# A change to a kernel

A Trainium2 kernel in Tile. Each change is traced through the code before it is run; then its result is given, and at the end why.

## The inputs

From the reference program:

~~~python
D_MODEL = 1024
BATCH = 1
SEQ = 256
DEPTH = 2
N_A_LAYERS = (DEPTH + 1) // 2
N_B_LAYERS = DEPTH - N_A_LAYERS
HEAD_DIM = 64
N_HEADS = D_MODEL // HEAD_DIM
N_KV = 4
GQA_R = N_HEADS // N_KV
KV_DIM = N_KV * HEAD_DIM
NUM_BUCKETS = 32
MAX_DISTANCE = 2048
CMP_BLOCK = 32
CMP_STRIDE = 16
CMP_HIDDEN = 256
SEL_BLOCK = 64
SEL_TOPN = 8
SEL_Q_CHUNK = 16
FORCE_BONUS = 100.0
WIN = 256
BAND_BLOCK = 128
DILATIONS = ((128, 1), (512, 4), (2048, 16))
N_DIL = len(DILATIONS)
FFN_HIDDEN = -(-8 * D_MODEL // (3 * 256)) * 256
RMS_EPS = 1e-6
NEG_INF = -1e30
A_IN_DIM = D_MODEL + 6 * KV_DIM + 3 * N_HEADS
B_Q_DIM = N_DIL * D_MODEL
SHARED_KV_DIM = N_DIL * 2 * KV_DIM
DEPTH_2 = 1
CHUNK = 64
Q_BLOCK = 128
A_HEADS = 8
A_HEAD_DIM = 64
A_WIDTH = A_HEADS * A_HEAD_DIM
IDX_HEADS = 4
IDX_DIM = 64
TOPK_MAX = 256
REL_BUCKETS = 32
REL_MAX_DIST = 128
SSM_GROUPS = 16
SSM_GROUP_CH = 16
SSM_WIDTH = SSM_GROUPS * SSM_GROUP_CH
SSM_STATE = 64
DT_MIN = 0.001
DT_MAX = 0.1
MEM_TOKENS = 256
def setup_inputs(seed=0):
    out = dict(first_inputs(seed))
    for name, value in second_inputs(seed + 1).items():
        if name != "x":
            out[name + "_2"] = value
    return out
def setup_inputs(seed=0):
    import zlib
    import numpy as np
    out = dict(_drawn_inputs(seed))
    spreads = {}
    factors = {'a_b_gate': 2.858,
     'a_pe_k': 4.849,
     'kv_norm': 2.996,
     'ffn1_norm_2': 4.311,
     'mix_norm_2': 3.569,
     'a_q_gain_2': 8.0,
     'a_k_gain_2': 8.0,
     'ssm_lambda_re_2': 64.0,
     'ssm_lambda_im_2': 27.008,
     'ssm_log_dt_2': 29.76,
     'ssm_b_re_2': 38.496,
     'ssm_b_im_2': 37.824,
     'ssm_c_re_2': 39.936,
     'ssm_c_im_2': 36.856,
     'mem_norm_2': 8.0,
     'm_q_gain_2': 8.0,
     'm_k_gain_2': 8.0,
     'ffn2_norm_2': 7.12,
     'final_norm_2': 7.801,
     'rel_bias_2': 3.456}
    for name, (base, spread) in spreads.items():
        noise = np.random.default_rng([zlib.crc32(name.encode()), seed]).standard_normal(out[name].shape)
        drawn = base * np.exp(spread * noise) if base else spread * noise
        out[name] = __import__('jax').numpy.asarray(drawn.astype(out[name].dtype))
    for name, factor in factors.items():
        out[name] = (out[name] * factor).astype(out[name].dtype)
    return out
~~~

## The kernel

This version passes the check below. Parts that the changes do not touch are left out, as marked.

~~~python
import itertools
import math
from contextlib import ExitStack
import numpy as np
import concourse.bass as bass
import concourse.tile as tile
from concourse import mybir
from concourse.bass import ds, ts
F32 = mybir.dt.float32
F32R = mybir.dt.float32r
AF = mybir.ActivationFunctionType
ALU = mybir.AluOpType
AX = mybir.AxisListType
PSUM = bass.MemoryType.PSUM
P = 128
S = 256
D = 1024
KD = D // P
FF = 2816
KF = FF // P
EPS = 1e-6
BIG = 1e30
AHEAD = 400
BEHIND = 100
WARM = 12
NU = 384
GAINS = [
# ... lines 28 to 45 left out
VOFF, NVEC = _layout()
COFF = {}
# ... lines 48 to 51 left out
NCON = _n
def _bucket_causal(d):
    if d < 16:
        return d
    k = 0
    while k < 15 and d ** 16 >= 16 ** 16 * 2 ** (7 * (k + 1)):
        k += 1
    return 16 + k
def _bucket_both(r):
    n = abs(r)
    if n < 8:
        b = n
    else:
        k = 0
        while k < 7 and n * n >= 64 * 2 ** (k + 1):
            k += 1
        b = 8 + k
    return b + (16 if r > 0 else 0)
def _shape_consts():
# ... lines 71 to 77 left out
        for qb in range(2):
# ... lines 79 to 93 left out
    return con, oh.reshape(32, 2 * NU), um.reshape(16, 4 * NU)
def blocks(t):
    return t.rearrange("p (b q) -> p b q", b=2)
def flipped(t):
    return blocks(t)[:, :, ::-1]
class Builder:
    def __init__(self, ctx, tc, A):
        self.ctx, self.tc, self.nc, self.A = ctx, tc, tc.nc, A
        nc = self.nc
        e = ctx.enter_context
        self.cpool = e(tc.tile_pool(name="const", bufs=1))
        self.xpool = e(tc.tile_pool(name="xres", bufs=1))
        self.pad(e(tc.tile_pool(name="pad0", bufs=1)), 192)
        self.xs_pool = e(tc.tile_pool(name="xsplit", bufs=2))
        self.pad(e(tc.tile_pool(name="pad1", bufs=1)), 320)
        self.raw = e(tc.tile_pool(name="raw", bufs=4))
        self.wsp = e(tc.tile_pool(name="wsplit", bufs=4))
        self.tmp = e(tc.tile_pool(name="tmp", bufs=2))
        self.mm = e(tc.tile_pool(name="mm", bufs=2, space=PSUM))
        self.sc = e(tc.tile_pool(name="sc", bufs=2, space=PSUM))
        self.tr = e(tc.tile_pool(name="tr", bufs=2, space=PSUM))
        self.ov = e(tc.tile_pool(name="ov", bufs=2, space=PSUM))
        self.uid = 0
        self.turn = 0
        self.wide = True
        self.vec = self.cpool.tile([P, NVEC], F32, name="vec")
        self.gains = self.cpool.tile([P, KD * len(GAINS)], F32, name="gains")
        nc.scalar.dma_start(self.gains, A["vec"][:, :KD * len(GAINS)])
        self.con = self.cpool.tile([P, NCON], F32, name="con")
        self.ident = self.con[:, COFF["ident"]:COFF["ident"] + P]
        self.ones = self.cpool.tile([P, P], F32, name="ones")
        nc.vector.memset(self.ones, 1.0)
        self.mhalf = self.cpool.tile([P, 16], F32, name="mhalf")
        nc.gpsimd.memset(self.mhalf, -0.5)
        for _ in range(WARM):
            nc.tensor.matmul(self.bank("mm")[:, :P], self.ones, self.ones, start=True, stop=True)
    def rest(self):
        self.nc.sync.dma_start(self.con, self.A["con"])
        self.nc.sync.dma_start(self.vec, self.A["vec"])
    def pad(self, pool, nbytes):
        self.nc.gpsimd.memset(pool.tile([P, nbytes // 4], F32, name="pad"), 0.0)
    def n(self, s):
        self.uid += 1
        return f"{s}_{self.uid}"
    def v(self, name, w):
        o = VOFF[name]
        return self.vec[:, o:o + w]
    def load(self, w, r0, kb, c0, cols, dst=None):
        nc = self.nc
        t = self.raw.tile([P, 8 * 256], F32, tag="raw", name=self.n("raw"))
        v = t[:, :kb * cols].rearrange("p (k c) -> p k c", c=cols)
        nc.sync.dma_start(v, w[r0:r0 + kb * P, c0:c0 + cols].rearrange("(k p) c -> p k c", p=P))
        return v
    def split(self, v, kb, cols):
        nc = self.nc
        h = self.wsp.tile([P, 1024], F32R, tag="wh", name=self.n("wh"))
        l = self.wsp.tile([P, 1024], F32R, tag="wl", name=self.n("wl"))
        hv = h[:, :kb * cols].rearrange("p (k c) -> p k c", c=cols)
        lv = l[:, :kb * cols].rearrange("p (k c) -> p k c", c=cols)
        nc.scalar.activation(hv, v, AF.Copy)
        nc.vector.tensor_tensor(lv, v, hv.bitcast(F32), ALU.subtract)
        return [(hv[:, k], lv[:, k]) for k in range(kb)]
    def units(self, w, K, c0, cols=256, step=8):
        kbs = [min(8, K // P - k) for k in range(0, K // P, 8)]
        raws, r0 = [], 0
        for kb in kbs:
            raws.append((self.load(w, r0, kb, c0, cols), kb))
            r0 += kb * P
        g = P
        while 2 * g <= cols and 2 * g * kbs[0] <= 1024:
            g *= 2
        for c in range(0, cols, g):
            hl = [u for v, kb in raws for k in range(0, kb, step) for u in self.split(v[:, k:min(k + step, kb), c:c + g], min(step, kb - k), g)]
            for i in range(0, g, P):
                yield [(h[:, i:i + P], l[:, i:i + P]) for h, l in hl]
    def ahead(self, units):
        first = next(units)
        return itertools.chain([first], units)
    def wide_units(self, w, K, c0, cols):
        res = []
        n = 1024 // cols
        for k0 in range(0, K // P, 2 * n):
            kb = min(2 * n, K // P - k0)
            v = self.load(w, k0 * P, kb, c0, cols)
            for k in range(0, kb, n):
                m = min(n, kb - k)
                res += self.split(v[:, k:k + m, :], m, cols)
        return res
    def mm3(self, ps, pairs):
        nc = self.nc
        n = len(pairs)
        for i, ((sh, sl), (mh, ml)) in enumerate(pairs):
            nc.tensor.matmul(ps, sh, mh, start=(i == 0), stop=False)
            nc.tensor.matmul(ps, sh, ml, start=False, stop=False)
            nc.tensor.matmul(ps, sl, mh, start=False, stop=(i == n - 1))
    def bank(self, tag):
        return getattr(self, tag).tile([P, 512], F32, tag=tag, name=self.n(tag))
    def take(self):
        tag = "mm"
        if self.wide:
            tag = ("mm", "sc", "tr", "mm", "sc", "tr", "ov")[self.turn % 7]
            self.turn += 1
        return self.bank(tag)
    def proj(self, unit, X):
        o = self.take()[:, :S]
        self.mm3(o, list(zip(unit, X)))
        return o
    def proj_tok(self, wide, X, tb, cols):
        o = self.take()[:, :cols]
        sl = slice(tb * P, tb * P + P)
        self.mm3(o, [((xh[:, sl], xl[:, sl]), w) for (xh, xl), w in zip(X, wide)])
        return o
    def split_act(self, src, name, k, pool=None, flip=False):
        nc = self.nc
        src = flipped(src) if flip else blocks(src)
        pool, pre = (pool, name) if pool else (self.xs_pool, "x")
        h = pool.tile([P, S], F32R, tag=f"{pre}h{k}", name=self.n(name + "h"))
        l = pool.tile([P, S], F32R, tag=f"{pre}l{k}", name=self.n(name + "l"))
        h3, l3 = blocks(h), blocks(l)
        nc.scalar.activation(h3, src, AF.Copy)
        nc.vector.tensor_tensor(l3, src, h3.bitcast(F32), ALU.subtract)
        return h, l
    def gain(self, name, k):
        return self.gains[:, VOFF[name] + k:VOFF[name] + k + 1]
    def gsplit(self, x, g, k):
        nc = self.nc
        h = self.xs_pool.tile([P, S], F32R, tag=f"xh{k}", name=self.n("xh"))
        l = self.xs_pool.tile([P, S], F32R, tag=f"xl{k}", name=self.n("xl"))
        nc.scalar.activation(h, x, AF.Copy, scale=g)
        nc.vector.scalar_tensor_tensor(l, x, g, h.bitcast(F32), ALU.mult, ALU.subtract)
        return h, l
    def sq_begin(self):
        return self.tmp.tile([P, 2, S], F32, tag="sqacc", name=self.n("sqacc"), bufs=1)
    def sq_add(self, acc, x, k, scale=1.0):
        nc = self.nc
        if k == 0:
            nc.scalar.activation(acc[:, 0], x, AF.Square, scale=scale)
        elif k == KD - 1:
            nc.scalar.activation(acc[:, 1], x, AF.Square, scale=scale)
        else:
            s = self.tmp.tile([P, S], F32, tag="sq", name=self.n("sq"), bufs=3)
            nc.scalar.activation(s, x, AF.Square, scale=scale)
            nc.gpsimd.tensor_tensor(acc[:, 0], acc[:, 0], s, ALU.add)
    def sq_sum(self, ps, acc):
        for tb in range(2):
            for i in range(2):
                self.nc.tensor.matmul(ps[:, tb:tb + 1], acc[:, i, tb * P:tb * P + P], self.ones[:, 0:1], start=(i == 0), stop=(i == 1))
    def rms(self, ss):
        nc = self.nc
        v = self.tmp.tile([P, 2], F32, tag="rv", name=self.n("rv"))
        nc.vector.tensor_scalar(v, ss, 1.0 / D, EPS, ALU.mult, ALU.add)
        r = self.tmp.tile([P, 2], F32, tag="rr", name=self.n("rr"), bufs=4)
        nc.gpsimd.tensor_tensor(r, v, self.mhalf[:, 0:2], ALU.pow)
        return r
    def rows(self, r):
        ps = self.bank("ov")[:, :S]
        for tb in range(2):
            self.nc.tensor.matmul(ps[:, tb * P:tb * P + P], r[:, tb:tb + 1].to_broadcast([P, P]), self.ident, start=True, stop=True)
        return ps
    def rows_kept(self, r):
        R = self.tmp.tile([P, S], F32, tag="R", name=self.n("R"))
        self.nc.vector.tensor_copy(R, self.rows(r))
        return R
    def rstd(self, acc):
        ps = self.bank("ov")
        self.sq_sum(ps, acc)
        r = self.rms(ps[:, 0:2])
        return self.rows_kept(r), r
    def norm_all(self, xs, gains):
        acc = self.sq_begin()
        X = [[] for _ in gains]
        with self.tc.high_priority(offset=AHEAD):
            for k in range(KD):
                for i, g in enumerate(gains):
                    X[i].append(self.gsplit(xs[k], self.gain(g, k), k))
            for k in range(KD):
                self.sq_add(acc, xs[k], k)
            R, r = self.rstd(acc)
        return X, R, r
    def norm_twice(self, pool, xs, first, second):
        nc = self.nc
        gg = pool.tile([P, KD], F32, name="gg")
        o1, o2 = VOFF[first], VOFF[second]
        nc.vector.tensor_tensor(gg, self.gains[:, o1:o1 + KD], self.gains[:, o2:o2 + KD], ALU.mult)
        acc, acc2 = self.sq_begin(), pool.tile([P, 2, S], F32, name="sqacc2")
        X = []
        with self.tc.high_priority(offset=AHEAD):
# ... lines 281 to 287 left out
            ss2 = pool.tile([P, 2], F32, name="ss2")
# ... lines 289 to 294 left out
            R = self.rows_kept(r2)
        self.scale(xs, first, self.rows(r1))
        return X, R
    def ffn(self, xs, gain, w_up, w_down, factor, between=None, after=None, skew=0):
        nc, tc = self.nc, self.tc
        with tc.tile_pool(name=self.n("hid"), bufs=1) as hp:
            if skew:
                self.pad(hp, skew)
            if after:
                X, R = self.norm_twice(hp, xs, after, gain)
            else:
                (X,), R, _ = self.norm_all(xs, [gain])
            H = []
            for mp in range(KF // 2):
# ... lines 309 to 312 left out
                for c in range(2):
# ... lines 314 to 316 left out
                    a = hp.tile([P, S], F32, tag="fa", name=self.n("fa"), bufs=2)
                    nc.vector.tensor_tensor(a, pa, R, ALU.mult)
                    b = hp.tile([P, S], F32, tag="fb", name=self.n("fb"), bufs=2)
# ... lines 320 to 322 left out
                    h = hp.tile([P, S], F32R, name=self.n("hh"), tag=f"hh{k}")
                    l = hp.tile([P, S], F32R, name=self.n("hl"), tag=f"hl{k}")
# ... lines 325 to 328 left out
    def out_proj(self, xs, w, K, X, factor):
        nc = self.nc
        for mp in range(4):
            for c, u in enumerate(self.units(w, K, mp * 256)):
                ps = self.proj(u, X)
                m = 2 * mp + c
                nc.vector.scalar_tensor_tensor(xs[m], ps, float(factor), xs[m], ALU.mult, ALU.add)
    def bias_rows(self):
        nc, A = self.nc, self.A
        self.u1 = nc.dram_tensor("u1_scratch", (4, 16, NU), F32, kind="Internal").ap()
        self.u2 = nc.dram_tensor("u2_scratch", (8, NU), F32, kind="Internal").ap()
        with self.tc.tile_pool(name="biasb", bufs=1) as bp:
            oh = bp.tile([32, 2 * NU], F32, name="oh")
            nc.sync.dma_start(oh, A["oh"])
            um = bp.tile([16, 4 * NU], F32, name="um")
            nc.sync.dma_start(um, A["um"])
            rbt = bp.tile([32, 24], F32, name="rbt")
# ... lines 346 to 349 left out
            u = bp.tile([16, 4, NU], F32, name="u1")
# ... lines 351 to 355 left out
            u2 = bp.tile([8, NU], F32, name="u2")
            nc.vector.tensor_scalar(u2, ps2[:8, :NU], -1.0, None, ALU.mult)
            nc.scalar.dma_start(self.u2, u2)
    def bias_tile(self, pool, u, row0, heads, tag, bufs):
        t = pool.tile([P, heads, S], F32, tag=tag, name=self.n("bt"), bufs=bufs)
        src = bass.AP(u.tensor, row0 * NU, [[1, P], [NU, heads], [1, S]])
        self.nc.sync.dma_start(t, src)
        return t
    def pv_transposed(self, pt_pool, Pm, i, width=384):
        nc = self.nc
        ps = self.bank("tr")
        nc.tensor.transpose(ps[:, 0:128], Pm[:, 0:128], self.ident)
        nc.tensor.transpose(ps[:, 128:256], Pm[:, 128:256], self.ident)
        nc.tensor.transpose(ps[:, 256:384], Pm[:, 256:384], self.ident)
        pt = pt_pool.tile([P, width], F32, tag="pt", name=self.n("pt"), bufs=4)[:, :384]
        if i % 4 == 3:
            nc.vector.tensor_copy(pt, ps[:, :384])
        else:
            nc.scalar.activation(pt, ps[:, :384], AF.Copy)
        return pt
    def pv_mm(self, O, i, V, pt, start, stop):
        nc = self.nc
        o = O[64 * i:64 * i + 64]
        nc.tensor.matmul(o[:, 0:256], V[0], pt[:, 0:256], start=start, stop=False, skip_group_check=True)
        nc.tensor.matmul(o[:, 128:256], V[1], pt[:, 256:384], start=False, stop=stop, skip_group_check=True)
    def pv_pair(self, O, V, pts, start, stop):
        nc = self.nc
        for kb, (q0, q1, c0) in enumerate(((0, 256, 0), (128, 256, 256))):
            for i, pt in enumerate(pts):
                nc.tensor.matmul(O[64 * i:64 * i + 64, q0:q1], V[kb], pt[:, c0:c0 + q1 - q0], start=(start and kb == 0), stop=(stop and kb == 1), skip_group_check=True)
    def evac_k(self, dst, ps, R):
        self.nc.vector.tensor_tensor(dst, ps, R, ALU.mult)
    def key_parts(self, pool, ps, R, dst):
        nc = self.nc
        t = pool.tile([P, S], F32, tag="kt", name=self.n("kt"), bufs=2)
        nc.vector.tensor_tensor(t, ps, R, ALU.mult)
        t = blocks(t)
        for gp in range(2):
            h, o = slice(64 * gp, 64 * gp + 64), slice(64 - 64 * gp, 128 - 64 * gp)
            H, L = dst(gp)
            nc.scalar.activation(H[h], t[h], AF.Copy)
            nc.vector.tensor_tensor(L[h], t[h], H[h].bitcast(F32), ALU.subtract)
            nc.scalar.activation(H[o], t[h], AF.Copy)
            nc.gpsimd.tensor_tensor(L[o], t[h], H[h].bitcast(F32), ALU.subtract)
    def query_parts(self, pool, ps, Rn, tags):
        nc = self.nc
        t = pool.tile([P, S], F32, tag="kt", name=self.n("qt"), bufs=2)
        nc.vector.tensor_tensor(flipped(t), blocks(ps), blocks(Rn), ALU.mult)
        res = []
        for i, tag in enumerate(tags):
            h, o = slice(64 * i, 64 * i + 64), slice(64 - 64 * i, 128 - 64 * i)
            q = pool.tile([P, S], F32R, name=self.n("q"), tag=tag, bufs=1)
            nc.scalar.activation(q[h], t[h], AF.Copy)
            nc.vector.tensor_tensor(q[o], t[h], q[h].bitcast(F32), ALU.subtract)
            res.append(q)
        return res
    def nsa(self, xs, first):
        nc, tc, A = self.nc, self.tc, self.A
        w = A["a_w_in"]
        ukc = itertools.chain(*first)
        (X,), R, r = self.norm_all(xs, ["norm_mix0"])
        with tc.high_priority(offset=-BEHIND):
            self.bias_rows()
        with ExitStack() as es:
            ap = es.enter_context(tc.tile_pool(name="nsa", bufs=1))
            Rn = ap.tile([P, S], F32, name="Rn")
            nc.scalar.activation(Rn, R, AF.Copy, scale=-0.125)
            KH = [ap.tile([P, 2, 2, P], F32R, name=f"KH{g}") for g in range(4)]
            KL = [ap.tile([P, 2, 2, P], F32R, name=f"KL{g}") for g in range(4)]
            Kc = ap.tile([P, 4, 32], F32, name="Kcmp")
            nc.gpsimd.memset(Kc, 0.0)
            Vc = ap.tile([P, 4, 4, 64], F32, name="Vc")
            Vs = ap.tile([P, 2, 2, S], F32, name="Vsw")
            G = ap.tile([P, 2, 48], F32, name="gates")
            Gv = G.rearrange("p t (h b) -> p t h b", b=3)
            cm = self.con[:, COFF["cmask"]:COFF["cmask"] + 64].rearrange("p (t n) -> p t n", t=2)
            zos = [ap.tile([P, 2, 4, 32], F32, name=f"zo{i}") for i in range(2)]
            for zo in zos:
                nc.gpsimd.memset(zo, 0.0)
            cp = es.enter_context(tc.tile_pool(name="cmp", bufs=1))
            QP = {g: [] for g in range(4)}
            uq = {}
            def queries(k):
                g, j = divmod(k, 2)
                if j == 0:
                    uq[g] = self.units(w, D, g * 256)
                QP[g] += self.query_parts(ap, self.proj(next(uq[g]), X), Rn, [f"q{g % 2}_{2 * j + i}" for i in range(2)])
            def keys(br, units):
                for mt, u in enumerate(units):
                    self.key_parts(ap, self.proj(u, X), R, lambda gp: (KH[2 * mt + gp][:, :, br], KL[2 * mt + gp][:, :, br]))
            blks, kcs = [], []
            def windows(wi, units):
                nm = "kv"[wi]
                if wi == 0:
                    kcs.append(cp.tile([P, 2, 2, S], F32, name="kcv", tag="kcv"))
# ... lines 451 to 453 left out
                blk = cp.tile([P, 16, 60], F32, name="blk" + nm)
# ... lines 455 to 479 left out
            def hidden(hb, half):
                w1 = [self.load(A["a_w1_" + nm], 1024 * half, 8, 0, 256) for nm in ("k", "v")]
                for c in range(8 * half, 8 * half + 8):
                    for i in range(2):
                        nc.tensor.matmul(hb[64 * i:64 * i + 60, :256], blks[i][:, c, :], w1[i][:, c % 8, :], start=(c == 0), stop=(c == 15), skip_group_check=True)
            def compression(hb):
                h1 = cp.tile([P, 256], F32, name="h1")
# ... lines 487 to 493 left out
                for nm in ("k", "v"):
                    w2[nm] = cp.tile([P, 2, 2, 64], F32, name="w2" + nm)
# ... lines 496 to 498 left out
                h1t = cp.tile([P, 2, 60], F32, name="h1t")
# ... lines 500 to 504 left out
                h1r = cp.tile([P, 2, 4, 4, 32], F32, name="h1r", tag="kcv")
# ... lines 506 to 521 left out
            O = []
            def begin(g):
                st = {"T": self.bias_tile(ap, self.u1, g * 4, 4, "T", 2), "P": {}}
                for nm in ("mst", "den"):
                    st[nm] = ap.tile([P, 4, 2, 2], F32, name=self.n(nm), tag=nm, bufs=2)
                return st
            def scores(g, st, j):
                T, mst, den = st["T"], st["mst"], st["den"]
                for hh in (2 * j, 2 * j + 1):
                    pss = []
                    for qb in range(2):
                        ps = self.bank("sc")[:, :256 * (qb + 1)]
                        for i, K in enumerate((KH, KL)):
                            nc.tensor.matmul(ps, QP[g][hh][:, qb * P:qb * P + P], K[g][:, :qb + 1], start=(i == 0), stop=(i == 1))
                        pss.append(ps.rearrange("p (b r k) -> p b r k", r=2, k=P))
                    for br in range(2):
                        z = ap.tile([P, 384], F32, name=self.n("z"), tag="z", bufs=12)
                        st["P"][hh, br] = z
                        for qb in range(2):
                            nk = 128 * (qb + 1)
                            zz = z[:, 128 * qb:128 * qb + nk]
                            m = mst[:, hh, br, qb:qb + 1]
                            nc.vector.tensor_tensor_reduce(
                                zz.rearrange("p (b k) -> p b k", k=P), pss[qb][:, :, br], T[:, hh, S - nk:S].rearrange("p (b k) -> p b k", k=P),
                                1.0, 3e38, ALU.add, ALU.min, m)
                            nc.scalar.activation(zz, zz, AF.Exp, bias=m, scale=-1.0, accum_out=den[:, hh, br, qb:qb + 1])
            def compressed(g, st):
                T = st["T"]
                zc = ap.tile([P, 2, 4, 15], F32, name=self.n("zc"), tag="zc", bufs=2)
                nc.gpsimd.memset(zc[:, 0, :, 7:15], BIG)
                zo = zos[g % 2]
                bk = self.bank("ov")
                ps, zt = bk[:, 0:S], bk[:, S:2 * S]
                for hh in range(4):
                    nc.tensor.matmul(ps[32 * hh:32 * hh + 32], Kc[:, g], QP[g][hh].bitcast(F32), start=True, stop=True, tile_position=(0, 32 * hh))
                sc = ap.tile([P, S], F32, name=self.n("pc"), tag="pc", bufs=2)
# ... lines 558 to 563 left out
                mc = ap.tile([P, 2, 4], F32, name=self.n("mc"), tag="mc", bufs=2)
                nc.vector.tensor_reduce(mc, zc, AX.X, ALU.min)
                nc.gpsimd.tensor_tensor(zc, mc.unsqueeze(3).to_broadcast([P, 2, 4, 15]), zc, ALU.subtract)
                nc.scalar.activation(zc, zc, AF.Exp)
                nc.gpsimd.tensor_tensor(zc, zc, cm[:, :, 0:15].unsqueeze(2).to_broadcast([P, 2, 4, 15]), ALU.mult)
                nc.vector.tensor_reduce(mc, zc, AX.X, ALU.add)
                nc.vector.tensor_scalar(mc, mc, 1e-30, None, ALU.max)
                nc.vector.reciprocal(mc, mc)
                nc.vector.tensor_tensor(mc, mc, Gv[:, :, 4 * g:4 * g + 4, 0], ALU.mult)
                nc.gpsimd.tensor_tensor(zo[:, :, :, 0:15], zc, mc.unsqueeze(3).to_broadcast([P, 2, 4, 15]), ALU.mult)
                for qb in range(2):
                    nc.tensor.transpose(ps[:, qb * P:qb * P + P], zo[:, qb].rearrange("p h n -> p (h n)"), self.ident)
                pc = ap.tile([P, S], F32, name=self.n("pc"), tag="pc", bufs=2)
                nc.vector.tensor_copy(pc, ps)
                st["pc"] = pc
            def values(g, st, j):
                den = st["den"][:, 2 * j:2 * j + 2]
                nc.vector.reciprocal(den, den)
                nc.vector.tensor_tensor(den, den, Gv[:, :, 4 * g + 2 * j:4 * g + 2 * j + 2, 1:3].rearrange("p t h b -> p h b t"), ALU.mult)
                Op = self.bank("ov")[:, :S]
                ptss = []
                for br in range(2):
                    pts = []
                    for i in range(2):
                        z = st["P"][2 * j + i, br]
                        nc.vector.tensor_scalar(z[:, 0:128], z[:, 0:128], den[:, i, br, 0:1], None, ALU.mult)
                        nc.vector.tensor_scalar(z[:, 128:384], z[:, 128:384], den[:, i, br, 1:2], None, ALU.mult)
                        pts.append(self.pv_transposed(ap, z, br + 2 * i))
                    ptss.append(pts)
                for br in range(2):
                    self.pv_pair(Op, [Vs[:, br, tb, 64 * g:64 * g + 64] for tb in range(2)], ptss[br], br == 0, False)
                nc.tensor.matmul(Op, Vc[:, g, 2 * j:2 * j + 2, :].rearrange("p i d -> p (i d)"), st["pc"], start=False, stop=True, skip_group_check=True)
                O.append(self.split_act(Op, "o", 2 * g + j, flip=True))
            windows(0, ukc)
            windows(1, self.units(w, D, 1280))
            keys(0, self.units(w, D, 1536))
            queries(0)
            keys(1, self.units(w, D, 2048))
            self.wide = False
            st = [begin(0)]
            hb = self.bank("ov")
# ... lines 605 to 608 left out
            compression(hb)
            queries(1)
            compressed(0, st[0])
            scores(0, st[0], 1)
            queries(2)
            values_in(0)
            for k in range(8):
                g, j = divmod(k, 2)
                if k > 1:
                    if j == 0:
                        st.append(begin(g))
                    scores(g, st[g], j)
                if 1 < k < 7:
                    queries(k + 1)
                if k > 1 and j == 0:
                    compressed(g, st[g])
                if k:
                    values((k - 1) // 2, st[(k - 1) // 2], (k - 1) % 2)
            values(3, st[3], 1)
        self.wide = True
        self.out_proj(xs, A["a_w_out"], D, O, 1.0)
    def dilated(self, xs):
        nc, tc, A = self.nc, self.tc, self.A
        (XK, XQ), R, r = self.norm_all(xs, ["kv_norm", "norm_mix1"])
        with tc.tile_pool(name="dil", bufs=1) as ap:
            Rn = ap.tile([P, S], F32, name="Rn1")
            nc.scalar.activation(Rn, R, AF.Copy, scale=-0.125)
            KH = [[ap.tile([P, S], F32R, name=f"KH{d}{g}") for g in range(4)] for d in range(3)]
            KL = [[ap.tile([P, S], F32R, name=f"KL{d}{g}") for g in range(4)] for d in range(3)]
            V = ap.tile([P, 3, 2, S], F32, name="Vd")
            Q, O, Z = {}, [], {}
            def queries(g, d):
                for j, u in enumerate(self.units(A["b_w_q"], D, d * D + g * 256)):
                    for i, q in enumerate(self.query_parts(ap, self.proj(u, XQ), Rn, [f"q{g % 2}_{d}_{2 * j + i}" for i in range(2)])):
                        Q[d, 4 * g + 2 * j + i] = q
            T = {}
            def scores(h):
                g = h // 4
                if h % 2 == 0:
                    for d in range(3):
                        T[d] = self.bias_tile(ap, self.u1, (1 + d) * 16 + h, 2, "T", 6)
                mst = ap.tile([P, 3, 2], F32, name=self.n("mst"), tag="mst", bufs=4)
                den = ap.tile([P, 2, 3], F32, name=self.n("den"), tag="den", bufs=4)
                rden = ap.tile([P, 2], F32, name=self.n("rden"), tag="rden", bufs=4)
                zs = []
                for d in range(3):
                    z = ap.tile([P, 384], F32, name=self.n("z"), tag="z", bufs=9)
                    zs.append(z)
                    bk = self.bank("sc")
                    for qb in range(2):
                        ps = bk[:, qb * S:qb * S + S]
                        for i, K in enumerate((KH, KL)):
                            nc.tensor.matmul(ps, Q[d, h][:, qb * P:qb * P + P], K[d][g], start=(i == 0), stop=(i == 1))
                    for qb in range(2):
                        nk = 128 * (qb + 1)
                        nc.vector.tensor_tensor_reduce(
                            z[:, 128 * qb:128 * qb + nk], bk[:, qb * S:qb * S + nk], T[d][:, h % 2, S - nk:S], 1.0,
                            mst[:, d - 1, qb:qb + 1] if d else 3e38, ALU.add, ALU.min, mst[:, d, qb:qb + 1])
                for d in range(3):
                    for qb in range(2):
                        zz = zs[d][:, 128 * qb:128 * (2 * qb + 1)]
                        nc.scalar.activation(zz, zz, AF.Exp, bias=mst[:, 2, qb:qb + 1], scale=-1.0, accum_out=den[:, qb, d:d + 1])
                nc.vector.tensor_reduce(rden, den, AX.X, ALU.add)
                nc.vector.reciprocal(rden, rden)
                Z[h] = zs, rden
            def values(p):
                g = p // 2
                (z0, r0), (z1, r1) = Z.pop(2 * p), Z.pop(2 * p + 1)
                Op = self.bank("ov")[:, :S]
                def turned(d):
                    return [self.pv_transposed(ap, z[d], 0) for z in (z0, z1)]
                pts = turned(0)
                for d in range(3):
                    nxt = turned(d + 1) if d < 2 else None
                    self.pv_pair(Op, [V[:, d, tb, 64 * g:64 * g + 64] for tb in range(2)], pts, d == 0, d == 2)
                    pts = nxt
                ps = self.bank("tr")[:, :S]
                for tb in range(2):
                    for i, r in enumerate((r0, r1)):
                        nc.tensor.matmul(ps[64 * i:64 * i + 64, tb * P:tb * P + P], r[:, tb:tb + 1].to_broadcast([P, 64]), self.ident, start=True, stop=True, skip_group_check=True)
                Rd = ap.tile([P, S], F32, name=self.n("Rd"), tag="kt", bufs=2)
                nc.scalar.activation(Rd, ps, AF.Copy)
                o = ap.tile([P, S], F32, name=self.n("od"), tag="kt", bufs=2)
                nc.vector.tensor_tensor(o, Op, Rd, ALU.mult)
                O.append(self.split_act(o, "o", p, flip=True))
            for d in range(3):
                for mt, u in enumerate(self.units(A["kv_w"], D, d * 512)):
                    self.key_parts(ap, self.proj(u, XK), R, lambda gp: (blocks(KH[d][2 * mt + gp]), blocks(KL[d][2 * mt + gp])))
                wv = self.wide_units(A["kv_w"], D, d * 512 + 256, 256)
                for tb in range(2):
                    ps = self.proj_tok(wv, XK, tb, 256)
                    nc.vector.tensor_scalar(V[:, d, tb, :], ps, r[:, tb:tb + 1], None, ALU.mult)
            self.wide = False
            for d in range(3):
                queries(0, d)
            for h in range(16):
                scores(h)
                if h % 4 < 3 and h < 12:
                    queries(h // 4 + 1, h % 4)
                if h and h % 2 == 0:
                    values(h // 2 - 1)
            values(7)
        self.wide = True
        self.out_proj(xs, A["b_w_out"], D, O, 1.0)
    def final(self, xs, gain):
        acc = self.sq_begin()
        with self.tc.high_priority(offset=AHEAD):
            for k in range(KD):
                self.sq_add(acc, xs[k], k)
            ps = self.bank("ov")
            self.sq_sum(ps, acc)
            R = self.rows(self.rms(ps[:, 0:2]))
        self.scale(xs, gain, R)
    def scale(self, xs, gain, R):
        for k in range(KD):
            self.nc.vector.scalar_tensor_tensor(xs[k], xs[k], self.gain(gain, k), R, ALU.mult, ALU.mult)
    def exp_exact(self, pool, dst, x, n, tag):
        nc = self.nc
        xc = pool.tile([P, n], F32, name=self.n("ex"), tag=tag + "x")
        kf = pool.tile([P, n], F32, name=self.n("ek"), tag=tag + "k")
        p = pool.tile([P, n], F32, name=self.n("ep"), tag=tag + "p")
        bits = pool.tile([P, n], mybir.dt.int32, name=self.n("eb"), tag=tag + "b")
        nc.vector.tensor_scalar(xc, x, -87.0, 88.0, ALU.max, ALU.min)
        nc.vector.tensor_scalar(kf, xc, 1.4426950408889634, 12582912.0, ALU.mult, ALU.add)
        nc.vector.tensor_scalar(kf, kf, -12582912.0, None, ALU.add)
        nc.vector.scalar_tensor_tensor(xc, kf, -0.693359375, xc, ALU.mult, ALU.add)
        nc.vector.scalar_tensor_tensor(xc, kf, 2.12194440e-4, xc, ALU.mult, ALU.add)
        nc.vector.tensor_scalar(bits, kf, 127.0, 8388608.0, ALU.add, ALU.mult)
        nc.vector.tensor_scalar(p, xc, 1.0 / 5040, None, ALU.mult)
        for c in (1.0 / 720, 1.0 / 120, 1.0 / 24, 1.0 / 6, 0.5, 1.0):
            nc.vector.scalar_tensor_tensor(p, p, c, xc, ALU.add, ALU.mult)
        nc.vector.scalar_tensor_tensor(dst, p, 1.0, bits.bitcast(F32), ALU.add, ALU.mult)
    def s5_consts(self, pool):
        nc = self.nc
        t = {}
        def new(nm):
            t[nm] = pool.tile([P, 8], F32, name="s5" + nm)
            return t[nm]
        lr, li = self.v("lam_re", 8), self.v("lam_im", 8)
        V = nc.vector
# ... lines 749 to 753 left out
        V.tensor_scalar(n, th, 1.0 / (2 * math.pi), 12582912.0, ALU.mult, ALU.add)
        V.tensor_scalar(n, n, -12582912.0, None, ALU.add)
        c1 = 6.28125
        c2 = float(np.float32(2 * math.pi - c1).view(np.uint32) & np.uint32(0xFFFFF000))
# ... lines 758 to 765 left out
        nc.scalar.activation(c, a, AF.Sin)
        ar, ai, den, fr, fi, q = (new(x) for x in ("ar", "ai", "den", "fr", "fi", "q"))
        V.tensor_tensor(ar, mag, c, ALU.mult)
        V.tensor_scalar(ar, ar, -1.0, None, ALU.add)
        V.tensor_tensor(ai, mag, s, ALU.mult)
        V.tensor_tensor(den, lr, lr, ALU.mult)
        V.tensor_tensor(q, li, li, ALU.mult)
        V.tensor_tensor(den, den, q, ALU.add)
        V.reciprocal(den, den)
        V.tensor_tensor(fr, ar, lr, ALU.mult)
        V.tensor_tensor(q, ai, li, ALU.mult)
        V.tensor_tensor(fr, fr, q, ALU.add)
        V.tensor_tensor(fr, fr, den, ALU.mult)
        V.tensor_tensor(fi, ai, lr, ALU.mult)
        V.tensor_tensor(q, ar, li, ALU.mult)
        V.tensor_tensor(fi, fi, q, ALU.subtract)
        V.tensor_tensor(fi, fi, den, ALU.mult)
        return t
    def s5_prepare(self, keep):
        nc, tc = self.nc, self.tc
        V, G = nc.vector, nc.gpsimd
        self.rot = nc.dram_tensor("rot_scratch", (8, P, 2, S), F32, kind="Internal").ap()
        self.bt = nc.dram_tensor("bt_scratch", (2, 2, P, 512), F32, kind="Internal").ap()
        self.s5_mag = keep.tile([P, 8], F32, name="s5mag")
        self.s5_zc = keep.tile([P, 8, 3, 32], F32, name="s5zc")
        G.memset(self.s5_zc, 0.0)
        def vw(nm, a):
            o = VOFF[nm] + 64 * a
            return self.vec[:, o:o + 64].rearrange("p (s c) -> p s c", c=16)
        with tc.tile_pool(name="s5pre", bufs=1) as pool:
            def new(nm, shape):
                return pool.tile(shape, F32, name=self.n(nm), tag=nm)
# ... lines 798 to 804 left out
            for a in range(2):
                sl = slice(4 * a, 4 * a + 4)
                Z = new("Z", [P, 2, 640])
# ... lines 808 to 824 left out
                CS = new("CS", [P, 4, 2, S])
# ... lines 826 to 833 left out
                L = 1
# ... lines 835 to 851 left out
    def s5(self, pool, ypool, us):
        nc = self.nc
        V, G = nc.vector, nc.gpsimd
        Y = []
        for a in range(2):
            BT = pool.tile([P, 2, 512], F32, name=self.n("BT"), tag="BT", bufs=1)
            nc.sync.dma_start(BT, self.bt[a].rearrange("i p c -> p i c"))
            yp = self.bank("ov")[:, :S]
            for b in range(4):
                s = 4 * a + b
                def new(nm):
                    return pool.tile([P, S], F32, name=self.n(nm), tag=nm, bufs=2)
                CS = pool.tile([P, 2, S], F32, name=self.n("CSr"), tag="CSr", bufs=2)
# ... lines 865 to 886 left out
            y = pool.tile([P, S], F32, name=self.n("y"), tag="y", bufs=1)
# ... lines 888 to 892 left out
    def mem_norm(self, keep):
        nc = self.nc
        acc = self.sq_begin()
        self.XM = []
        for k in range(KD):
            m = keep.tile([P, S], F32, name=self.n("mem"), tag="mem", bufs=2)
            nc.scalar.dma_start(m, self.A["memT"][k * P:(k + 1) * P, :])
            self.XM.append(self.gsplit(m, self.gain("mem_norm_2", k), k))
            self.sq_add(acc, m, k)
        Rm, self.rm = self.rstd(acc)
        self.Rm = keep.tile([P, S], F32, name="Rm")
        nc.scalar.activation(self.Rm, Rm, AF.Copy)
    def mem_project(self, keep):
        nc, A = self.nc, self.A
        self.mk = []
        for i, u in enumerate(self.units(A["w_mem_kv_2"], D, 0)):
            x = keep.tile([P, S], F32, name=f"mk{i}", tag="mem", bufs=2)
            nc.vector.tensor_tensor(x, self.proj(u, self.XM), self.Rm, ALU.mult)
            self.mk.append(x)
        wv = self.wide_units(A["w_mem_kv_2"], D, 256, 256)
        self.MV = keep.tile([P, 2, S], F32, name="MV")
        for tb in range(2):
            ps = self.proj_tok(wv, self.XM, tb, 256)
            nc.vector.tensor_scalar(self.MV[:, tb, :], ps, self.rm[:, tb:tb + 1], None, ALU.mult)
    def mem_keys(self, keep):
        nc = self.nc
        self.KM = KM = keep.tile([P, 2, 2, S], F32, name="KM")
# ... lines 920 to 930 left out
    def head_ss(self, ps, col, x):
        nc = self.nc
        sq = self.tmp.tile([P, S], F32, tag="sq", name=self.n("sq"), bufs=3)
        nc.scalar.activation(sq, x, AF.Square)
        bo = self.con[:, COFF["bones"]:COFF["bones"] + 2]
        for tb in range(2):
            nc.tensor.matmul(ps[:, tb * 16 + col:tb * 16 + col + 2], sq[:, tb * P:tb * P + P], bo, start=True, stop=True)
    def head_rstd(self, pool, ps, n):
        nc = self.nc
        v = pool.tile([P, 2, n], F32, name=self.n("hv"), tag="hv", bufs=2)
        nc.vector.tensor_scalar(v, ps[:, 0:32].rearrange("p (t c) -> p t c", t=2)[:, :, :n], 1.0 / 64, EPS, ALU.mult, ALU.add)
        r = pool.tile([P, 2, n], F32, name=self.n("hr"), tag="hr", bufs=2)
        nc.gpsimd.tensor_tensor(r, v, self.mhalf[:, 0:1].unsqueeze(2).to_broadcast([P, 2, n]), ALU.pow)
        return r
    def head_rows(self, pool, r, col):
        nc = self.nc
        ps = self.bank("tr")
        for tb in range(2):
            b = pool.tile([P, 2, 64], F32, name=self.n("hb"), tag="hb", bufs=2)
            nc.vector.tensor_copy(b, r[:, tb, col:col + 2].unsqueeze(2).to_broadcast([P, 2, 64]))
            nc.tensor.matmul(ps[:, tb * P:tb * P + P], b.rearrange("p i d -> p (i d)"), self.ident, start=True, stop=True)
        return ps[:, :S]
    def mixer(self, xs):
        nc, tc, A = self.nc, self.tc, self.A
        V, G = nc.vector, nc.gpsimd
        w = A["w_in_2"]
        (X,), R, _ = self.norm_all(xs, ["mix_norm_2"])
        with ExitStack() as es:
            mp = es.enter_context(tc.tile_pool(name="mix", bufs=1))
            def new(nm, shape, pool=mp):
                return pool.tile(shape, F32, name=self.n(nm), tag=nm)
            def evac(nm, u, pool=mp, view=blocks):
                x = new(nm, [P, S], pool)
                V.tensor_tensor(view(x), blocks(self.proj(u, X)), blocks(R), ALU.mult)
                return x
            s5 = ExitStack()
            sp = s5.enter_context(tc.tile_pool(name="s5", bufs=1))
# ... lines 968 to 971 left out
            KI = new("KI", [P, 2, S])
# ... lines 973 to 976 left out
            wf = self.tmp.tile([P, S], F32, tag="sq", name="wf", bufs=3)
# ... lines 978 to 983 left out
            VA = new("VA", [P, 2, 64])
# ... lines 985 to 999 left out
            KA = new("KA", [P, 2, S])
# ... lines 1001 to 1016 left out
            KM, MV = self.KM, self.MV
            with s5:
                Y = self.s5(sp, mp, us)
            def gate(j):
                for c in range(2 * j, 2 * j + 2):
                    for u in self.units(w, D, 1476 + c * 256):
                        gt = mp.tile([P, S], F32, name=self.n("sg"), tag="sg", bufs=24)
                        V.tensor_tensor(gt, self.proj(u, X), R, ALU.mult)
                        nc.scalar.activation(gt, gt, AF.Tanh, scale=0.5)
                        yield gt
# ... lines 1027 to 1029 left out
            ap = es.enter_context(tc.tile_pool(name="att2", bufs=1))
            OA, OM = [], []
            for p in range(2):
                Op = self.bank("ov")[:, :S]
                st = ap.tile([P, 2, 2, 2], F32, name=self.n("stm"), tag="stm", bufs=2)
                zs = [ap.tile([P, 512], F32, name=self.n("zm"), tag="z", bufs=4) for _ in range(2)]
# ... lines 1036 to 1043 left out
                for i in range(2):
# ... lines 1045 to 1051 left out
                    pt = ap.tile([P, 512], F32, tag="pt", name=self.n("ptm"), bufs=4)
# ... lines 1053 to 1059 left out
            pen = ap.tile([P, 384], F32, name="pen")
            sco = ap.tile([P, 384], F32, name="sco")
# ... lines 1062 to 1064 left out
            for qb in range(2):
                nk = 128 * (qb + 1)
                s_ = sco[:, 128 * qb:128 * qb + nk]
                for p in range(2):
                    ps = self.bank("sc")
                    nc.tensor.matmul(ps[:, :2 * nk], qi[p][:, qb * P:qb * P + P], KI[:, :, 0:nk], start=True, stop=True)
                    rel = ap.tile([P, 512], F32, name=self.n("rel"), tag="rel", bufs=2)
# ... lines 1072 to 1074 left out
                m8 = ap.tile([P, 8], F32, name=self.n("m8"), tag="m8", bufs=2)
# ... lines 1076 to 1079 left out
            for p in range(4):
                Op = self.bank("ov")[:, :S]
                st = ap.tile([P, 2, 4], F32, name=self.n("st"), tag="st", bufs=3)
                zs = [ap.tile([P, 512], F32, name=self.n("z"), tag="z", bufs=4) for _ in range(2)]
                T2 = self.bias_tile(ap, self.u2, 2 * p, 2, "T2", 2)
                bp = ap.tile([P, 2, 384], F32, name=self.n("bp"), tag="bp", bufs=1)
# ... lines 1086 to 1105 left out
            M = []
            for m4 in range(0, KD, 4):
                uga = self.units(A["w_glu_2"], 256, m4 * P, 512)
                ugb = self.units(A["w_glu_2"], 256, D + m4 * P, 512)
                for gt in G1[m4:m4 + 4]:
                    pb = self.proj(next(ugb), Y)
                    sb = mp.tile([P, S], F32, name=self.n("sb"), tag="sb", bufs=2)
# ... lines 1113 to 1122 left out
            MX = []
# ... lines 1124 to 1131 left out
STAGES = ["nsa", "ffn0", "dil", "ffn1", "fin1", "ffn1_2", "mix", "ffn2_2", "fin2"]
def body(tc, A, out, stages=None):
    stages = stages or STAGES
    with ExitStack() as ctx:
# ... lines 1136 to 1138 left out
        for k in range(KD):
            x = b.xpool.tile([P, S], F32, name=f"x{k}")
# ... lines 1141 to 1148 left out
        for s in stages:
            if s in ("ffn1", "fin1", "ffn1_2", "mix") and late is None:
                late = ctx.enter_context(tc.tile_pool(name="late", bufs=1))
# ... lines 1152 to 1163 left out
                def between():
                    if "ffn1" not in stages:
                        b.mem_norm(late)
                        b.mem_project(late)
                    b.mem_keys(late)
                    b.s5_prepare(late)
# ... lines 1170 to 1183 left out
def _pack(I):
    f = np.float32
    def cols(v):
        return np.ascontiguousarray(np.asarray(v, f).reshape(-1, P).T)
    A = {}
    vec = np.zeros((P, NVEC), f)
    def put(name, a):
        vec[:, VOFF[name]:VOFF[name] + a.shape[1]] = a
# ... lines 1192 to 1214 left out
    def states(a):
        return np.ascontiguousarray(np.asarray(a, f).reshape(8, P, 16).transpose(1, 0, 2).reshape(P, 128))
# ... lines 1217 to 1225 left out
        A[n] = np.asarray(I[n], f)
# ... lines 1227 to 1229 left out
        A[n] = np.asarray(I[n][0], f)
# ... lines 1231 to 1234 left out
def kernel(**inputs):
# ... lines 1236 to 1239 left out
    feed, A = {}, {}
    for name, a in arrays.items():
        A[name] = nc.dram_tensor(f"in_{name}_dram", a.shape, mybir.dt.from_np(a.dtype), kind="ExternalInput").ap()
        feed[f"in_{name}_dram"] = a
    out = nc.dram_tensor("out_0_dram", (D, S), F32, kind="ExternalOutput").ap()
# ... lines 1245 to 1249 left out
~~~

## The check

Each version is built for the chip and then run in the instruction-level simulator with its race detector on. The run must end, and the outputs must be finite and agree with the reference within bounds. A version can fail by a data race, a semaphore race, a deadlock, NaN or inf, wrong values, a read of memory that it has not written, or a refusal by the build. The simulator fills memory that was never written with NaN and refuses most reads of bytes that still belong to an earlier tile. Tile gives a tile its slot at its first write; tiles of one tag take their slots in the order in which the code first writes them, while other ready work may be reordered; a deadlock over slots is found when the kernel is built.

## Change 1, to the kernel above

~~~diff
--- before.py
+++ after.py
@@ -637,10 +637,18 @@
             KL = [[ap.tile([P, S], F32R, name=f"KL{d}{g}") for g in range(4)] for d in range(3)]
             V = ap.tile([P, 3, 2, S], F32, name="Vd")
             Q, O, Z = {}, [], {}
-            def queries(g, d):
-                for j, u in enumerate(self.units(A["b_w_q"], D, d * D + g * 256)):
-                    for i, q in enumerate(self.query_parts(ap, self.proj(u, XQ), Rn, [f"q{g % 2}_{d}_{2 * j + i}" for i in range(2)])):
-                        Q[d, 4 * g + 2 * j + i] = q
+            def queries(p, d):
+                for u in self.units(A["b_w_q"], D, d * D + p * P, P):
+                    for i, q in enumerate(self.query_parts(ap, self.proj(u, XQ), Rn, [f"q{p % 2}_{d}_{i}" for i in range(2)])):
+                        Q[d, 2 * p + i] = q
+            def keys(d, mt):
+                for u in self.units(A["kv_w"], D, d * 512 + mt * P, P):
+                    self.key_parts(ap, self.proj(u, XK), R, lambda gp: (blocks(KH[d][2 * mt + gp]), blocks(KL[d][2 * mt + gp])))
+            def vals(d):
+                wv = self.wide_units(A["kv_w"], D, d * 512 + 256, 256)
+                for tb in range(2):
+                    ps = self.proj_tok(wv, XK, tb, 256)
+                    nc.vector.tensor_scalar(V[:, d, tb, :], ps, r[:, tb:tb + 1], None, ALU.mult)
             T = {}
             def scores(h):
                 g = h // 4
@@ -648,12 +656,9 @@
                     for d in range(3):
                         T[d] = self.bias_tile(ap, self.u1, (1 + d) * 16 + h, 2, "T", 6)
                 mst = ap.tile([P, 3, 2], F32, name=self.n("mst"), tag="mst", bufs=4)
-                den = ap.tile([P, 2, 3], F32, name=self.n("den"), tag="den", bufs=4)
-                rden = ap.tile([P, 2], F32, name=self.n("rden"), tag="rden", bufs=4)
-                zs = []
+                den = ap.tile([P, 2], F32, name=self.n("den"), tag="den", bufs=4)
+                z = ap.tile([P, 3, 384], F32, name=self.n("z"), tag="z", bufs=4)
                 for d in range(3):
-                    z = ap.tile([P, 384], F32, name=self.n("z"), tag="z", bufs=9)
-                    zs.append(z)
                     bk = self.bank("sc")
                     for qb in range(2):
                         ps = bk[:, qb * S:qb * S + S]
@@ -662,21 +667,19 @@
                     for qb in range(2):
                         nk = 128 * (qb + 1)
                         nc.vector.tensor_tensor_reduce(
-                            z[:, 128 * qb:128 * qb + nk], bk[:, qb * S:qb * S + nk], T[d][:, h % 2, S - nk:S], 1.0,
+                            z[:, d, 128 * qb:128 * qb + nk], bk[:, qb * S:qb * S + nk], T[d][:, h % 2, S - nk:S], 1.0,
                             mst[:, d - 1, qb:qb + 1] if d else 3e38, ALU.add, ALU.min, mst[:, d, qb:qb + 1])
-                for d in range(3):
-                    for qb in range(2):
-                        zz = zs[d][:, 128 * qb:128 * (2 * qb + 1)]
-                        nc.scalar.activation(zz, zz, AF.Exp, bias=mst[:, 2, qb:qb + 1], scale=-1.0, accum_out=den[:, qb, d:d + 1])
-                nc.vector.tensor_reduce(rden, den, AX.X, ALU.add)
-                nc.vector.reciprocal(rden, rden)
-                Z[h] = zs, rden
+                for qb in range(2):
+                    zz = z[:, :, 128 * qb:128 * (2 * qb + 1)]
+                    nc.scalar.activation(zz, zz, AF.Exp, bias=mst[:, 2, qb:qb + 1], scale=-1.0, accum_out=den[:, qb:qb + 1])
+                nc.vector.reciprocal(den, den)
+                Z[h] = z, den
             def values(p):
                 g = p // 2
                 (z0, r0), (z1, r1) = Z.pop(2 * p), Z.pop(2 * p + 1)
                 Op = self.bank("ov")[:, :S]
                 def turned(d):
-                    return [self.pv_transposed(ap, z[d], 0) for z in (z0, z1)]
+                    return [self.pv_transposed(ap, z[:, d], 0) for z in (z0, z1)]
                 pts = turned(0)
                 for d in range(3):
                     nxt = turned(d + 1) if d < 2 else None
@@ -692,21 +695,24 @@
                 nc.vector.tensor_tensor(o, Op, Rd, ALU.mult)
                 O.append(self.split_act(o, "o", p, flip=True))
             for d in range(3):
-                for mt, u in enumerate(self.units(A["kv_w"], D, d * 512)):
-                    self.key_parts(ap, self.proj(u, XK), R, lambda gp: (blocks(KH[d][2 * mt + gp]), blocks(KL[d][2 * mt + gp])))
-                wv = self.wide_units(A["kv_w"], D, d * 512 + 256, 256)
-                for tb in range(2):
-                    ps = self.proj_tok(wv, XK, tb, 256)
-                    nc.vector.tensor_scalar(V[:, d, tb, :], ps, r[:, tb:tb + 1], None, ALU.mult)
-            self.wide = False
+                keys(d, 0)
             for d in range(3):
                 queries(0, d)
+            self.wide = False
             for h in range(16):
+                p, i = divmod(h, 2)
                 scores(h)
-                if h % 4 < 3 and h < 12:
-                    queries(h // 4 + 1, h % 4)
-                if h and h % 2 == 0:
-                    values(h // 2 - 1)
+                if h == 0:
+                    for d in range(3):
+                        vals(d)
+                if p < 7:
+                    for d in ((0, 1), (2,))[i]:
+                        queries(p + 1, d)
+                if h == 1:
+                    for d in range(3):
+                        keys(d, 1)
+                if p and i == 0:
+                    values(p - 1)
             values(7)
         self.wide = True
         self.out_proj(xs, A["b_w_out"], D, O, 1.0)
~~~

### Trace

1. The diff, hunk by hunk.
 - `queries(p, d)`: 128 columns at `d * D + p * P`; tags `q{p % 2}_{d}_{i}`; keys `Q[d, 2 * p + i]`.
 - New `keys(d, mt)` and `vals(d)`: the old K and V loop bodies as functions, K at 128 columns a call.
 - `scores`: `den` becomes `[P, 2]`, `rden` is gone, `z` becomes one `[P, 3, 384]` tile with `bufs=4`; three `Exp` per `qb` become one with a 3-D operand.
 - `values`: `turned` reads `z[:, d]`.
 - Driver: `keys(d, 0)` and `queries(0, d)` run with `self.wide` true; `vals` and `keys(d, 1)` move inside the head loop, where the later queries now run pair by pair.

2. Does `units` cope with `cols=P`? D/P = 8, so `kbs = [8]`. `load` uses 8*128 = 1024 of the raw tile's 2048 columns. `g = 128`, and `2 * g <= cols` is 256 <= 128, false, so g stays 128. The `c` loop has one trip, `split(v[:, 0:8, 0:128], 8, 128)` fills exactly 1024 columns, and one unit of 8 pairs is yielded. With the old 256 columns, 2*128*8 = 2048 exceeded 1024, so g was 128 there too; the units are alike.

3. Are the query columns the same heads? Old: group g, unit j started at `d*D + g*256 + j*128` and gave heads `4g + 2j + i`. New: p = 2g + j starts at `d*D + p*128` and gives heads `2p + i`. For p = 5: column 640, heads 10 and 11; old g = 2, j = 1: 512 + 128 = 640, heads 10, 11. For p = 7 the end is 896 + 128 = 1024. Equal. The half placement inside `query_parts` depends on `i` alone, and `i` is unchanged.

4. Are the keys present before `scores` reads `K[d][g]`? `keys(d, 0)` starts at `d * 512` and writes g = 0, 1; `keys(d, 1)` starts at `d * 512 + 128` and writes g = 2, 3. The lambda takes `d` and `mt` from the function's arguments and is called within that call, so no late binding. `g = h // 4` reaches 2 at h = 8; `keys(d, 1)` is traced at h = 1. Heads 0 to 7 read only g = 0, 1, written before the loop. `key_parts` fills both partition halves of H and L, as the full 128-row contraction needs.

5. Queries over the loop. Before: `queries(0, 0..2)`. h = 0 (p=0, i=0): `queries(1, 0)`, `queries(1, 1)`; h = 1: `queries(1, 2)`. h = 2 reads `Q[d, 2]` for all d, present. h = 6, 7 (p=3): queries for p = 4, first read at h = 8. h = 12, 13 produce p = 7; h = 14, 15 have `p < 7` false. No `KeyError`.
 Slots: `bufs=1` with parity. At h = 2, `queries(2, 0)` reuses `q0_0_i`, whose last readers are the matmuls of `scores(1)`, earlier in the code. At h = 2p, pair p+1 reuses pair p-1's slots, and heads 2p-2, 2p-1 are already traced. The release therefore never depends on later code.

6. Could `XK`, now live until h = 1, deadlock against `O`? Both come from `xs_pool`, tags `xh{k}`/`xl{k}`, two slots each: `norm_all` takes one for XK and one for XQ. `O.append(self.split_act(o, "o", p, flip=True))` is the third tile of `xh{p}`. Its first write for p = 0 is in `values(0)`, called at h = 2 after `scores(2)` and its queries. The last XK readers are `keys(2, 1)` at h = 1 and `vals(2)` at h = 0. So XK frees the slot from earlier work alone, while XQ remains until h = 13. `values(6)` at h = 14 and `values(7)` also find slots. No cycle.

7. `z` with `bufs=4`: h = 0, 1, 2 allocate three tiles, then `values(0)` frees heads 0, 1. h = 3 takes the fourth, h = 4 reuses one freed by `values(0)`, and `values(1)` follows at h = 4. At most three are live in code order before a `values`. `den` and `mst` have 4 as well; `den` lives as long as `z`. `T`: six slots, three per pair, pair p-1 finished when pair p+1 begins.

8. Is `V` written before `values(0)`? `vals(0..2)` at h = 0 write all `V[:, d, tb, :]`, read at h = 2. `wide_units` yields two splits per call (n = 4, k = 0, 4), within the four `wh` slots; both `proj_tok` calls of that `vals` use them, and the next call has the other two. `self.wide` is false there, so `take` uses the two `mm` banks, each evacuated at once by `tensor_scalar`. The DVE reads one PSUM input, legal.

9. Does the combined activation cover the same elements? qb = 0: `z[:, :, 0:128]`; qb = 1: `z[:, :, 128:384]`, i.e. [P, 3, 128] and [P, 3, 256], row step 384. All are written before by the reduce at d = 0, 1, 2 (`128*qb : 128*qb + nk`, 0:128 and 128:384), so no NaN bytes. The bias `mst[:, 2, qb]` is the running minimum after d = 2, the same for each d before the change, so one bias suffices. In place, element for element, partition from dim 0, later dims inside the row: legal.

10. Does `accum_out=den[:, qb:qb + 1]` sum over both free dims? Formerly each d had its own sum and `tensor_reduce` added three. The Trainium skill's activation-table page states that the accumulator output adds the results along the free dim into the engine's accumulator, for an instruction's elements; it does not single out a 3-D operand. The destination is one value per partition, so a total per instruction is the reading that fits. That leaves a small doubt over builder handling, with no printed line suggesting per-row accumulators. `reciprocal(den, den)` then gives `[P, 2]`, matching `r[:, tb:tb + 1]`.

11. `z[:, d]` is `[P, 384]`; `pv_transposed` slices 0:128, 128:256, 256:384, the same columns as the old per-d tile. `Z[h] = z, den` unpacks as `(z0, r0)`. The comprehension's `z` shadows nothing needed.

12. Shared `kt` tag, two slots: `key_parts`, `query_parts`, `Rd`, `o`. At h = 2 order is queries (three `kt`), then `Rd`, `o`. Each is consumed by its own following lines; `o` needs only `Rd` and `Op`. The `ov` bank of `Op` is freed by `o`. No holder waits for a later tile of its own tag.

13. `wide` during `queries(0, d)`: banks rotate over mm, sc, tr, ov, each read by `query_parts` directly, before `scores(0)` requests `sc`. `R` and `r` are still held: `R` and `rr` slots are reassigned only by a later norm, which Tile orders behind these readers.

14. Space: z goes from 9*1536 = 13824 to 4*4608 = 18432 bytes, +4608; q tags go from 24 to 12 tiles, -12288. Less in total. Lines of `body` are left out and not needed here.

15. Nothing found fails. Longer life of `XK` is closed by `values(0)` coming at h = 2 after `keys(d, 1)` at h = 1. The riskiest new access is the 3-D `Exp` with `accum_out`, closed by the single `[P, 1]` destination and the accumulator's stated behaviour. The forecast is that the version should pass, with the remaining doubt on that operand.

Verdict before the run: it passes the check (chance of passing: 87 in 100).

### Result

The version passed the check.

## Why change 1 passed

A near version deadlocked:

~~~text
DeadlockException: Deadlock detected!
Tile oh_885_5289 (needed by I-5291, InstActivation from kernel.py::213) is waiting for a slot of tag 'xh0' of pool 'xsplit' (bufs=2); all of that tag's slots are held by xh_710_4389, xh_712_4393.
Tile od_943_5567 (needed by I-5568, InstTensorTensor from kernel.py::695) is waiting for a slot of tag 'kt' of pool 'dil' (bufs=2); all of that tag's slots are held by Rd_942_5565, od_884_5287.
Tile bt_1077_6199 (needed by I-6200, InstDMACopy from kernel.py::362) is waiting for a slot of tag 'T' of pool 'dil' (bufs=6); all of that tag's slots are held by bt_1023_5960, bt_1024_5962, bt_1025_5964, bt_964_5680, bt_965_5682, bt_966_5684.
[cut]
~~~

From that version to this one:

~~~diff
--- before.py
+++ after.py
@@ -709,6 +709,7 @@
                     for d in ((0, 1), (2,))[i]:
                         queries(p + 1, d)
-                if i and 1 <= p <= 3:
-                    keys(p - 1, 1)
+                if h == 1:
+                    for d in range(3):
+                        keys(d, 1)
                 if p and i == 0:
                     values(p - 1)
~~~

The easiest place to break is the third tile of tag `xh0`. `norm_all` leaves `XK` and `XQ` in both slots, and `O.append(self.split_act(o, "o", p, flip=True))` needs one. `values(0)` comes at h = 2. The lines `if h == 1:` and `keys(d, 1)` put the last `XK` readers before it, as `vals` at h = 0 already is, so a slot frees from earlier work.

The near version ran `keys(p - 1, 1)` for p = 1 to 3 at i = 1, that is at h = 3, 5 and 7. Its `oh_885_5289` waits for `xh0`, held by `xh_710_4389` and `xh_712_4393`, which are the first tiles of `XK` and `XQ`: `norm_all` calls `gsplit` for both gains in turn, and each call takes two numbers. `od_884_5287`, the `o` of `values(0)` whose number comes just before `oh_885`, cannot be released until that split reads it, so it keeps a `kt` slot. `Rd_942_5565` takes the other, and `od_943_5567` waits. The evacuations of the `queries` and `keys` calls at h = 5 also need `kt`, in code order behind that tile, which is the `o` of `values(1)` at h = 4, so their projections keep both `mm` banks and the last `XK` readers, the matmuls of `keys(2, 1)` at h = 7, never run. The `T` wait is likely downstream.

The deciding rule, that one tag's tiles are first written in code order, comes from the stated check; that a slot returns only after every access to its tile is how Tile releases tiles; the message shows the holders.

The trace in hindsight. The forecast was right. Step 6 decided it: it names `XK` and `XQ` as the two `xh0` holders, places the third tile in `values(0)` at h = 2, and finds the last `XK` readers at h = 1 and h = 0.

Step 12 is false in "At h = 2 order is queries (three `kt`)". At i = 0 the tuple is `(0, 1)`, so two `queries` calls of one unit each make two `kt` tiles. Its last sentence, "No holder waits for a later tile of its own tag", is false too: `Rd` keeps its `kt` slot until `o`, a later `kt` tile, is written from it. No deadlock follows here, because the second slot is freed by earlier work.

Step 10's doubt, whether `accum_out` sums over both free dims of the 3-D operand, is settled for the simulator by the pass, not for the chip. No step rested on left-out lines.

To carry over. When projections are moved into a loop that later reuses their inputs' slots, check that the last reader of at least one of the inputs that hold the tag's slots is coded before the first write of the next tile of that tag, and that it does not wait on another tag held up behind that write.
